# A change to a kernel

A Trainium2 kernel in raw Bass. Each change is traced through the code before it is run; then its result is given, and at the end why.

## The inputs

From the reference program:

~~~python
D_MODEL = 1024
BATCH = 1
SEQ = 256
DEPTH = 1
DEC_BATCH = 8
DEC_SEQ = 1
PAST_LEN = 2048
PAGE_SIZE = 128
A_GROUPS = ((128, 1), (512, 4), (2048, 16))
N_A_GROUPS = len(A_GROUPS)
A_HEADS = 8
A_HEAD_DIM = 64
A_ROT_DIM = A_HEAD_DIM // 4
A_BAND = 128
A_SCALE = A_HEAD_DIM ** -0.5
ROPE_THETA = 500000.0
R_HEADS = 4
R_QK_DIM = D_MODEL // R_HEADS
R_V_DIM = 2 * R_QK_DIM
R_CHUNK = 128
R_THETA = 10000.0
D_FF = ((8 * D_MODEL // 3 + 127) // 128) * 128
EPS = 1e-6
NEG = -1e30
A_QKV_W = N_A_GROUPS * A_HEADS * A_HEAD_DIM
R_QK_W = R_HEADS * R_QK_DIM
R_V_W = R_HEADS * R_V_DIM
SPLIT_SIZES = (A_QKV_W, A_QKV_W, A_QKV_W, R_QK_W, R_QK_W, R_V_W, R_V_W, D_MODEL, D_MODEL)
SPLIT_POINTS = tuple(sum(SPLIT_SIZES[:i + 1]) for i in range(len(SPLIT_SIZES) - 1))
D_IN = sum(SPLIT_SIZES)
kernel_name = 'hybrid_dilated_retention_macaron_step'
_drawn_inputs = setup_inputs
def setup_inputs(seed: int = 0) -> dict:
    key = jax.random.key(seed)
    ks = jax.random.split(key, 19)
    f32 = jnp.float32
    def nrm(k, shape, scale):
        return jax.random.normal(k, shape, f32) * scale
    def gain(k, n):
        return 1.0 + 0.05 * jax.random.normal(k, (DEPTH, n), f32)
    kv_tail = (2, A_HEADS, A_HEAD_DIM)
    return {
        'x_prompt': nrm(ks[0], (BATCH, SEQ, D_MODEL), 1.0),
        'x_sample': nrm(ks[1], (DEC_BATCH, DEC_SEQ, D_MODEL), 1.0),
        'cache_kv_a0': nrm(ks[2], (DEPTH, DEC_BATCH, min(A_GROUPS[0][0], PAST_LEN)) + kv_tail, 1.0),
        'cache_kv_a1': nrm(ks[3], (DEPTH, DEC_BATCH, min(A_GROUPS[1][0], PAST_LEN)) + kv_tail, 1.0),
        'cache_kv_a2': nrm(ks[4], (DEPTH, DEC_BATCH, min(A_GROUPS[2][0], PAST_LEN)) + kv_tail, 1.0),
        'state_ret': nrm(ks[5], (DEPTH, DEC_BATCH, R_HEADS, R_QK_DIM, R_V_DIM), 0.5),
        'ffn1_norm': gain(ks[6], D_MODEL),
        'ffn1_in': nrm(ks[7], (DEPTH, D_MODEL, 2 * D_FF), D_MODEL ** -0.5),
        'ffn1_out': nrm(ks[8], (DEPTH, D_FF, D_MODEL), D_FF ** -0.5),
        'mix_norm': gain(ks[9], D_MODEL),
        'w_in': nrm(ks[10], (DEPTH, D_MODEL, D_IN), D_MODEL ** -0.5),
        'a_q_norm': gain(ks[11], A_HEAD_DIM),
        'a_k_norm': gain(ks[12], A_HEAD_DIM),
        'w_pa': nrm(ks[13], (DEPTH, A_HEADS * A_HEAD_DIM, D_MODEL), (A_HEADS * A_HEAD_DIM) ** -0.5),
        'w_pb': nrm(ks[14], (DEPTH, R_V_W, D_MODEL), R_V_W ** -0.5),
        'w_o': nrm(ks[15], (DEPTH, D_MODEL, D_MODEL), D_MODEL ** -0.5),
        'ffn2_norm': gain(ks[16], D_MODEL),
        'ffn2_in': nrm(ks[17], (DEPTH, D_MODEL, 2 * D_FF), D_MODEL ** -0.5),
        'ffn2_out': nrm(ks[18], (DEPTH, D_FF, D_MODEL), D_FF ** -0.5),
    }
def setup_inputs(seed=0):
    import zlib
    import numpy as np
    out = dict(_drawn_inputs(seed))
    spreads = {}
    factors = {'a_q_norm': 8.0, 'ffn2_norm': 3.014}
    for name, (base, spread) in spreads.items():
        noise = np.random.default_rng([zlib.crc32(name.encode()), seed]).standard_normal(out[name].shape)
        drawn = base * np.exp(spread * noise) if base else spread * noise
        out[name] = jnp.asarray(drawn.astype(out[name].dtype))
    for name, factor in factors.items():
        out[name] = (out[name] * factor).astype(out[name].dtype)
    return out
~~~

## The kernel

This version passes the check below. Parts that the changes do not touch are left out, as marked.

~~~python
from contextlib import ExitStack
import numpy as np
import concourse.bass as bass
from concourse import mybir
F32 = mybir.dt.float32
F32R = mybir.dt.float32r
ALU = mybir.AluOpType
ACT = mybir.ActivationFunctionType
AX = mybir.AxisListType
P = 128
D = 1024
KD = D // P
# ... lines 13 to 131 left out
def trunk_step(nc, xT, tables, gains, w16, w11, cache0, cache1, cache2, state_in,
               yT, kT_out, v_out, ret_out, kv0_out, kv1_out, kv2_out, state_out):
    caches, kv_outs = (cache0, cache1, cache2), (kv0_out, kv1_out, kv2_out)
    with ExitStack() as ctx:
# ... lines 136 to 917 left out
                last = nc.tensor.transpose(bank6[0:B, i * P:(i + 1) * P], qk[:, AT + 4 * n + i, S:T], ident)
            last.then_inc(qks_psum, 1)
        def act_samples_rows(act, n):
            act.wait_ge(qks_psum, n + 1)
            nc.scalar.activation(k_own_rows(n), bank6[0:B], ACT.Copy).then_inc(qks_out, 1)
        def by_parity(tokens):
            return tokens.rearrange("p (i c) -> p c i", c=2)
        def att_blocks(qb):
            wide, narrow = [(0, 0), (0, 1)], [(1, qb), (2, qb)]
            return narrow + wide if qb else wide + narrow
        def pe_scores(pe, i):
            pair, qb = i // 2, i % 2
            if i:
                pe.wait_ge(att_masked, 2 * i)
            else:
                pe.wait_ge(out_of["act"], p_gb.out0 + KD)
            at_ = (S * qb, S - S * qb, S - S * qb + P)
            for n in range(G):
                for r in range(2):
                    rows = slice(r * AE, (r + 1) * AE)
                    t = 4 * n + pair
                    keys = by_parity(qk[rows, AT + t, 0:S])
                    out = att4[:, r, at_[n]:at_[n] + (P if n else S)]
                    last = nc.tensor.matmul(out, qk[rows, t, qb:S:2], keys[:, qb] if n else keys, start=True, stop=True)
            last.then_inc(att_scores, 1)
        def dve_scores(dve, i, r):
            qb, n = i % 2, 2 * i + r
            dve.wait_ge(att_scores, i + 1)
            if i:
                dve.wait_ge(att_turned, n - 1)
            nc.vector.tensor_tensor_reduce(prob[r][:], att4[:, r], const("mask")[:, S * qb:S * qb + 2 * S], 1.0, LOWEST,
                                           ALU.add, ALU.max, att_m[:, r, 0:1]).then_inc(att_masked, 1)
            dve.wait_ge(att_masked, n + 1)
            nc.vector.tensor_scalar(att_m[:, r, 1:2], att_m[:, r, 0:1], -SCALE, None,
                                    ALU.mult).then_inc(att_negmax, 1)
            if r:
                dve_sum_inverse(dve, i, 0)
        def act_exp(act, i, r):
            act.wait_ge(att_negmax, 2 * i + r + 1)
            nc.scalar.activation(prob[r][:], prob[r][:], ACT.Exp, bias=att_m[:, r, 1:2], scale=SCALE,
                                 accum_out=att_m[:, r, 2:3]).then_inc(att_exp, 1)
        def dve_sum_inverse(dve, i, r):
            dve.wait_ge(att_exp, 2 * i + r + 1)
            nc.vector.reciprocal(att_m[:, r, 3:4], att_m[:, r, 2:3]).then_inc(att_inv, 1)
        def act_prob(act, i, r):
            act.wait_ge(att_inv, 2 * i + r + 1)
            nc.scalar.activation(prob[r][:], prob[r][:], ACT.Copy, scale=att_m[:, r, 3:4]).then_inc(att_prob, 1)
        def pe_turn(pe, i, r):
            pe.wait_ge(att_prob, 2 * i + r + 1)
            if r:
                pe.wait_ge(att_copied[0], i + 1)
            elif i:
                pe.wait_ge(att_copied[1], i)
            for n in range(4):
                last = nc.tensor.transpose(bank5[:, n * P:(n + 1) * P], prob[r][:, n * P:(n + 1) * P], ident)
            last.then_inc(att_turned, 1)
        def act_turned(act, i):
            act.wait_ge(att_turned, 2 * i + 1)
            if i:
                act.wait_ge(att_pv, i)
            nc.scalar.activation(probT[:, 0], bank5[:], ACT.Copy).then_inc(att_copied[0], 1)
        def dve_turned(dve, i):
            dve.wait_ge(att_turned, 2 * i + 2)
            if i:
                dve.wait_ge(att_pv, i)
            nc.vector.tensor_copy(probT[:, 1], bank5[:]).then_inc(att_copied[1], 1)
        def pe_pv(pe, i):
            pair = i // 2
            for r in range(2):
                pe.wait_ge(att_copied[r], i + 1)
            if i:
                pe.wait_ge(att_out, i)
            for n, (g, kb) in enumerate(att_blocks(i % 2)):
                for r in range(2):
                    c = g * AW + (2 * pair + r) * AE
                    last = nc.tensor.matmul(bank4[r * AE:(r + 1) * AE, 0:P], v_tok[:, kb, c:c + AE],
                                            probT[:, r, n * P:(n + 1) * P], start=n == 0, stop=n == 3)
            last.then_inc(att_pv, 1)
        def act_pv(act, i):
            pair, qb = i // 2, i % 2
# ... lines 998 to 1004 stand in the diff
            if n < ITEMS:
                sp.wait_ge(key_sum, 2 * n + 2)
            else:
                sp.wait_ge(dec_v_done, n - ITEMS + 1)
        def kv_landed(n):
            return sum(32 if m < ITEMS else 128 for m in range(n % 3, n + 1, 3))
        def sp_kv_load(sp, n):
            if n >= 3:
                kv_used(sp, n - 3)
            c, g = n % ITEMS // G, n % G
            dil = GROUPS[g][1]
            for half in range(2):
                buffer = kv_buffer(n, half)
                if n < ITEMS:
                    rows = caches[g][4 * c:4 * c + 4].rearrange("b w c -> (b w) c").rearrange(
                        "(p k d) c -> p k d c", k=4, d=dil)
                    sp.dma_start(buffer[:], rows[:, 2 * half:2 * half + 2, 0, 0:AW]).then_inc(kv_in[n % 3], 16)
                else:
                    two = caches[g][4 * c + 2 * half:4 * c + 2 * half + 2].rearrange("b (p k d) c -> k p b d c", k=4, d=dil)
                    for k in range(4):
                        sp.dma_start(buffer[32 * k:32 * k + 32], two[k, :, :, 0, AW:2 * AW]).then_inc(kv_in[n % 3], 16)
        def pool_pack(pool):
            nc.gpsimd.memset(q_pack[:], 0.0).then_inc(q_packed, 1)
            pool.wait_ge(q_packed, 1)
            pool.wait_ge(qks_done, 1)
            nc.gpsimd.memset(scoreT[:], 0.0).then_inc(q_packed, 1)
            for g in range(G):
                to = q_pack[:].rearrange("p n (j i) -> p n j i", j=4)[:, :, :, 2 * g:2 * g + 2]
                nc.gpsimd.tensor_copy(to, qk[:, 4 * g:4 * g + 4, S:T].rearrange("p n (c j) -> p n j c", c=2)).then_inc(q_packed, 1)
            nc.gpsimd.tensor_tensor(own_prod[:], qk[:, 0:AT, S:T], qk[:, AT:2 * AT, S:T], ALU.mult).then_inc(q_packed, 1)
        def pool_pad(pool):
            pool.wait_ge(small_step, 4)
            nc.gpsimd.memset(dec_pT[:], 0.0).then_inc(q_packed, 1)
        def pe_q_rows(pe):
            pe.wait_ge(q_packed, 2 + G)
            pe.wait_ge(state_new, 2 * STATES)
            for n in range(4):
                last = nc.tensor.transpose(bank6[:, n * P:(n + 1) * P], q_pack[:, n], ident)
            last.then_inc(q_rows, 1)
        def pe_own_score(pe):
            pe.wait_ge(os_out, 1)
            pe.wait_ge(q_packed, 3 + G)
            for t in range(AT):
                a = 2 * (AT - 1 - t)
                for j in range(4):
                    last = nc.tensor.matmul(bank7[32 * j:32 * j + 32, 0:2], head[:, a:a + 32], own_prod[:, t, j:B:4],
                                            start=t == 0, stop=t == AT - 1)
            last.then_inc(own_scored, 1)
        def spread_buffer(i):
            return q_wide[1 - i if i < 2 else 1 if i == 2 else 0]
        def dve_key_spread(dve, i):
            if i == 0:
                dve.wait_ge(q_rows, 1)
            if i >= 2:
                dve.wait_ge(key_mul, (2, 4, 8, 10)[i - 2])
            c, g = i // G, i % G
            nc.vector.stream_shuffle(spread_buffer(i)[:], bank6[:], [2 * g + c] * 32).then_inc(key_spread, 1)
        def key_product(eng, ops, i, half):
            eng.wait_ge(kv_in[i % 3], kv_landed(i))
            eng.wait_ge(key_spread, i + 1)
            if i:
                eng.wait_ge(key_mul, 2 * i + half)
            elif half:
                eng.wait_ge(key_mul, 1)
            keys = kv_buffer(i, half)
            ops.tensor_tensor(keys[:], keys[:], spread_buffer(i)[:].unsqueeze(1).to_broadcast([P, 2, AW]),
                              ALU.mult).then_inc(key_mul, 1)
        def dve_key_product(dve, i, half):
            key_product(dve, nc.vector, i, half)
        def pool_key_product(pool, i, half):
            key_product(pool, nc.gpsimd, i, half)
        def dve_key_sum(dve, i, half):
            dve.wait_ge(key_mul, 2 * i + half + 1)
            if i == 0:
                dve.wait_ge(q_packed, 2)
            if i == G and half == 0:
                dve.wait_ge(soft_step, 1)
            g = i % G
            to = scoreT[:].rearrange("p (k x) -> p k x", k=4)[:, 2 * half:2 * half + 2, AH * g:AH * g + AH]
            nc.vector.tensor_reduce(to, kv_buffer(i, half)[:].rearrange("p k (h e) -> p k h e", h=AH), AX.X,
# ... lines 1085 to 1109 left out
            nc.scalar.activation(pR[:, c, 0:P + 1], pR[:, c, 0:P + 1], ACT.Exp, bias=dec_m[:, c, 3:4], scale=SCALE,
                                 accum_out=dec_m[:, c, 4:5]).then_inc(soft_exp, 1)
        def dve_soft_sum(dve, c):
            at_ = SOFT * c + 7 + (c == 0)
            dve.wait_ge(soft_exp, c + 1)
            m = dec_m[:, c]
            nc.vector.stream_shuffle(m[:, 5:6], m[:, 4:5], TURN).then_inc(soft_step, 1)
            nc.vector.stream_shuffle(m[:, 6:7], m[:, 4:5], TURN2).then_inc(soft_step, 1)
            dve.wait_ge(soft_step, at_ + 2)
            nc.vector.scalar_tensor_tensor(m[:, 0:1], m[:, 5:6], m[:, 4:5], m[:, 6:7], ALU.add, ALU.add).then_inc(soft_step, 1)
            dve.wait_ge(soft_step, at_ + 3)
            nc.vector.reciprocal(m[:, 0:1], m[:, 0:1]).then_inc(soft_step, 1)
            dve.wait_ge(soft_step, at_ + 4)
            nc.vector.tensor_scalar(pR[:, c, 0:P + 1], pR[:, c, 0:P + 1], m[:, 0:1], None, ALU.mult).then_inc(dec_dve, 1)
            dve.wait_ge(dec_dve, 2 * c + 1)
            if c:
                dve.wait_ge(dec_pe, 1)
            nc.vector.tensor_scalar(dec_diag[:], const("own_pick"), pR[:, c, P:P + 1], None, ALU.mult).then_inc(dec_dve, 1)
        def pe_dec_turn(pe, c):
            pe.wait_ge(dec_dve, 2 * c + 2)
            if c:
                pe.wait_ge(dec_out, 2)
            nc.tensor.transpose(bank7[:, P:2 * P], pR[:, c, 0:P], ident)
            rsel = TABLES["rsel"][0]
            nc.tensor.matmul(bank7[0:32 * G, 2 * P:2 * P + 4 * AH], tab[:, rsel + 4 - 4 * c:rsel + 4 - 4 * c + 32 * G],
                             dec_diag[:], start=True, stop=True).then_inc(dec_pe, 1)
        def act_dec_turn(act, c):
            act.wait_ge(dec_pe, c + 1)
            if c:
                act.wait_ge(dec_v_done, G)
            else:
                act.wait_ge(q_packed, 4 + G)
            nc.scalar.activation(dec_pT[:, 0:P], bank7[:, P:2 * P], ACT.Copy).then_inc(dec_act, 1)
            nc.scalar.activation(dec_own[0:32 * G, c], bank7[0:32 * G, 2 * P:2 * P + 4 * AH], ACT.Copy).then_inc(dec_act, 1)
        def pe_dec_v(pe, i):
            c, g = i // G, i % G
            if g == 0:
                pe.wait_ge(dec_act, 2 * c + 2)
            n = ITEMS + i
            pe.wait_ge(kv_in[n % 3], kv_landed(n))
            for j in range(4):
                a = 32 * j + AH * g
                last = nc.tensor.matmul(bank7[32 * j:32 * j + 32, :], dec_pT[:, a:a + 32], kv_buffer(n, j // 2)[:, j % 2],
                                        start=g == 0, stop=g == G - 1)
            last.then_inc(dec_v_done, 1)
        def dve_dec_own_rows(dve, c):
            dve.wait_ge(dec_v_done, G * (c + 1))
            if c:
                dve.wait_ge(dec_gathered, 1)
            nc.vector.tensor_tensor(v_own[:].rearrange("p (h e) -> p h e", h=AH),
                                    bank7[:].rearrange("p (h e) -> p h e", h=AH),
                                    const("own_head").unsqueeze(2).to_broadcast([P, AH, AE]),
                                    ALU.mult).then_inc(v_own_done, 1)
        def pe_dec_gather(pe, c):
            pe.wait_ge(v_own_done, c + 1)
            pe.wait_ge(vs_out, AT)
            for n in range(4):
                nc.tensor.matmul(bank7[:, 8 * n:8 * n + 8], v_s[:, n * P:(n + 1) * P],
                                 dec_own[0:32 * G, c, 8 * n:8 * n + 8], start=n == 0, stop=False, skip_group_check=True)
            for n in range(4):
                last = nc.tensor.matmul(bank7[:, 8 * n:8 * n + 8], v_own[:, n * P:(n + 1) * P],
                                        const("own_seq"), start=False, stop=n == 3, skip_group_check=True)
            last.then_inc(dec_gathered, 1)
        def dve_dec_out(dve, c):
            dve.wait_ge(dec_gathered, c + 1)
            for r in range(2):
                rows = slice(r * AE, (r + 1) * AE)
                nc.vector.tensor_copy(oa[rows, :, S + 4 * c:S + 4 * c + 4],
                                      bank7[rows, 0:32].rearrange("p (n r b) -> p n r b", n=4, r=2)[:, :, r]
                                      ).then_inc(dec_out, 1)
        fi1, fo1, p_qr, p_kr, p_vr, p_gr, p_qk, p_v, p_gb, p_pb, p_ga, p_pa, p_wo, fi2, fo2 = phases
        SPREAD_AT = {18 + u: u for u in range(AT // 2)}
        SPREAD_AT.update({28 + u: AT // 2 + u for u in range(AT // 2)})
        PAIR_STEP = 6
        STATE_TURN = {s: [slot for slot in (s - 2, s - 1) if slot in STATE_SLOT] for s in range(2, 3 * AT - 3, 2)}
        STATE_TURN[3 * AT - 3] = [3 * AT - 4]
        V_TURNED = {t: t - 4 for t in range(4, AT)}
        V_LAST = 4
        ATT_AT = 5
        ATT = AH
# ... lines 1190 to 1201 stand in the diff
        block = ctx.enter_context(nc.Block())
        @block.sync
        def _(sp):
            for n in range(4):
                two = slice(2 * n, 2 * n + 2)
                sp.dma_start(x[:, two], xT[:, two]).then_inc(x_in[n], 16)
                if n == 0:
                    sp.dma_start(gain[:], gains).then_inc(gain_in, 16)
            for n in range(1, HI_RING):
                load(sp, n)
            sp.dma_start(tab[:, 0:EARLY], tables[:, 0:EARLY]).then_inc(const_in, 16)
            for n in range(HI_RING, RAW_RING):
                load(sp, n)
            sp.wait_ge(pe_half, 1)
            sp.dma_start(tab[:, EARLY:], tables[:, EARLY:]).then_inc(tab_in, 16)
            ROWS = 256
            pieces = []
            for g in (2, 1, 0):
                n = caches[g].shape[0] * caches[g].shape[1]
                src = caches[g].rearrange("b w c -> (b w) c")
                dst = kv_outs[g].rearrange("b w c -> (b w) c")
                for a in range(0, n, ROWS):
                    if a + ROWS < n:
                        pieces.append((dst, src, a, ROWS))
                    else:
                        pieces += [(dst, src, a, ROWS - 16), (dst, src, a + ROWS - 16, 15)]
            def roll(sp, c):
                dst, src, a, rows = pieces[c]
                sp.dma_start(dst[a:a + rows], src[a + 1:a + 1 + rows]).then_inc(rolled, 16)
            first = 4 * (fi1.quads + fo1.quads) // 3
            for c in range(first):
                sp.wait_ge(pe_half, 3 * c + 2)
                roll(sp, c)
            done = first
            def roll_more(sp, n):
                nonlocal done
                for _ in range(n):
                    if done < len(pieces):
                        roll(sp, done)
                        done += 1
            def ret_store(sp, h):
                if h:
                    sp.wait_ge(ret_stored, 16 * h)
                sp.wait_ge(snew_out, 2 * h + 2)
                sp.dma_start(ret_out[h].rearrange("(p r) e -> p (r e)", r=2),
                             s_new[h % 2][:].rearrange("p r e -> p (r e)")).then_inc(ret_stored, 16)
            for q in range(p_qr.q0, p_gr.q0):
                for j in range(0, 4, 2):
                    sp.wait_ge(pe_half, 4 * q + j)
                    roll_more(sp, j // 2 + q % 2 * (1 - j // 2))
            sp.wait_ge(rr_done, 2 * RH)
            sp.wait_ge(rr_pool, 6 * RH)
            for n in range(4):
                sp_state_load(sp, n)
            for h in range(RH):
                sp_state_store(sp, 2 * h)
                if h in (1, 2):
                    sp_state_load(sp, 2 * h + 3)
                roll_more(sp, 1)
                if h == RH - 1:
                    sp.wait_ge(ret_stored, 16 * (RH - 1))
                    sp_state_load(sp, 10)
                sp_state_store(sp, 2 * h + 1)
                ret_store(sp, h)
                if h < 2:
                    sp_state_load(sp, 2 * h + 4)
                if h == 2:
                    for n in (8, 9):
                        sp_state_load(sp, n)
            for n in (11, 12):
                sp_state_load(sp, n)
            for n in range(8, STATES):
                sp_state_store(sp, n)
                if n == 9:
                    sp.wait_ge(ob_done, RH)
                    for later in range(13, 16):
                        sp_state_load(sp, later)
                ahead = n + 6 if n < 23 else n + 3
                if n >= 10 and ahead < STATES and (n < 23 or n >= 26):
                    sp_state_load(sp, ahead)
# ... lines 1282 to 1311 left out
        def _(act):
# ... lines 1313 to 1461 left out
            for i in range(16):
                if i == 0:
                    nc.scalar.activation(att_m[:, 0, 0:1], ones[:, 0:1], ACT.Exp)
                if i in SOFT_EXP:
                    act_soft_exp(act, SOFT_EXP[i])
# ... lines 1467 to 1494 left out
        def _(dve):
# ... lines 1496 to 1591 left out
            def dec_steps(u):
                if u in KEY_SPREAD:
                    dve_key_spread(dve, KEY_SPREAD[u])
                for n in KEY_PRODUCT.get(u, ()):
                    dve_key_product(dve, n // 2, n % 2)
                for n in KEY_SUM.get(u, ()):
                    dve_key_sum(dve, n // 2, n % 2)
                if u in SOFT_MAX:
                    dve_soft_max(dve, SOFT_MAX[u])
                if u in SOFT_SUM:
                    dve_soft_sum(dve, SOFT_SUM[u])
# ... lines 1603 to 1678 left out
        def _(pool):
# ... lines 1680 to 1709 left out
            for i in range(ITEMS):
# ... lines 1711 to 1713 left out
                for half in range(2):
                    if i in ON_POOL:
# ... lines 1716 to 1938 left out
~~~

## The check

Each version is built for the chip and then run in the instruction-level simulator with its race detector on. The run must end, and the outputs must be finite and agree with the reference within bounds. A version can fail by a data race, a semaphore race, a deadlock, NaN or inf, wrong values, a read of memory that it has not written, or a refusal by the build. The simulator fills memory that was never written with NaN and refuses most reads of bytes that still belong to an earlier tile.

## Change 1, to the kernel above

~~~diff
--- before.py
+++ after.py
@@ -998,7 +998,7 @@
             act.wait_ge(att_pv, i + 1)
             nc.scalar.activation(oa[:, pair, qb:S:2], bank4[:, 0:P], ACT.Copy).then_inc(att_out, 1)
         ITEMS = 2 * G
-        ON_POOL = (1, 2, 3, 4, 5)
+        ON_POOL = ()
         def kv_buffer(n, half):
             return kv[2 * (n % 3) + half]
         def kv_used(sp, n):
@@ -1190,12 +1190,12 @@
         DEC_TURN = {6: 0, 14: 1}
         DEC_V = {9: (0, 1), 11: (2,), 16: (3, 4), 17: (5,)}
         DEC_GATHER = {13: 0, 19: 1}
-        KEY_SPREAD = {-8: 0, -7: 1, -4: 2, -1: 3, 4: 4, 6: 5}
-        KEY_PRODUCT = {-6: (0,), -5: (1,)}
-        KEY_SUM = {-6: (0,), -5: (1,), -3: (2,), -2: (3,), 0: (4,), 1: (5,), 3: (6,), 4: (7,), 6: (8, 9), 8: (10, 11)}
-        SOFT_MAX = {1: 0, 9: 1}
-        SOFT_EXP = {2: 0, 10: 1}
-        SOFT_SUM = {3: 0, 11: 1}
+        KEY_SPREAD = {-8: 0, -6: 1, -4: 2, -1: 3, 2: 4, 4: 5}
+        KEY_PRODUCT = {-7: (0,), -6: (1,), -5: (2,), -4: (3,), -2: (4,), -1: (5,), 1: (6,), 2: (7,), 3: (8,), 4: (9,), 6: (10, 11)}
+        KEY_SUM = {-7: (0,), -6: (1,), -5: (2,), -4: (3,), -2: (4,), -1: (5,), 1: (6,), 2: (7,), 3: (8,), 4: (9,), 6: (10, 11)}
+        SOFT_MAX = {0: 0, 8: 1}
+        SOFT_EXP = {1: 0, 9: 1}
+        SOFT_SUM = {2: 0, 10: 1}
         OWN_ROWS = {12: 0, 18: 1}
         DEC_OUT = {13: 0, 19: 1}
         OA_SPLIT = {4: (0,), 5: (1, 2), 6: (3,)}
~~~

### Trace

1. The diff, hunk by hunk.
- `ON_POOL` goes from `(1, 2, 3, 4, 5)` to `()`. It touches who issues products 2 to 11, the `kv` buffers, `q_wide`, and increments of `key_mul`.
- `KEY_SPREAD`: spread 1 moves from -7 to -6, spread 4 from 4 to 2, spread 5 from 6 to 4. It touches `q_wide`, `bank6` reads, `key_spread`, and waits on `key_mul`.
- `KEY_PRODUCT`: all twelve halves are now issued by the vector engine.
- `KEY_SUM`: every sum now shares a slot with its product. It touches `scoreT` and `key_sum`.
- `SOFT_MAX`, `SOFT_EXP` and `SOFT_SUM` each move one slot earlier. They touch `soft_step`, `soft_exp`, `dec_dve`.

2. `ON_POOL`. The pool loop reads `for half in range(2): if i in ON_POOL:`. With an empty tuple the guarded body never runs. The printed helper for the pool is `pool_key_product`, which calls `key_product(pool, nc.gpsimd, i, half)`. Lines 1711 to 1713 and 1716 onward are left out, so the rest of that loop is not visible. What the printed code shows is that `key_mul` is incremented only at the end of `key_product`: `ALU.mult).then_inc(key_mul, 1)`. The count must also be exact, since product 2i+half waits for `key_mul` of 2i+half. So `key_mul` counts finished product halves.

After the change every one of those increments comes from the vector queue. Operand legality: `tensor_tensor` with two SBUF inputs is already what product 0 does there, with the same shapes. That closes legality.

3. The order inside one slot. `dec_steps(u)` is printed: first `if u in KEY_SPREAD: dve_key_spread(...)`, then the products, then the sums, then `dve_soft_max`, then `dve_soft_sum`. So where a spread and a product share a slot, the spread, with its waits, stands ahead of the product on the vector queue. The call sites of `dec_steps` are left out; the tables only make sense with u rising.

4. Waits of the spreads: `if i >= 2: dve.wait_ge(key_mul, (2, 4, 8, 10)[i - 2])`. Buffers from `spread_buffer`: item 0 uses `q_wide[1]`, item 1 `q_wide[0]`, item 2 `q_wide[1]`, items 3, 4 and 5 all `q_wide[0]`. So spread 2 waits for item 0 (2 halves), spread 3 for item 1 (4), spread 4 for item 3 (8), spread 5 for item 4 (10). Each wait protects the right buffer, so write-after-read on `q_wide` is ordered.

5. First trips by hand, all on the vector queue.
- u = -8: spread 0 waits `q_rows` 1; `key_spread` becomes 1.
- u = -7: product 0 needs `key_spread` 1 and `kv_in[0]`; `key_mul` becomes 1. Sum 0 waits `key_mul` 1.
- u = -6: spread 1 (`key_spread` 2, no `key_mul` wait); product 1 waits `key_mul` 1, then makes it 2; sum 1.
- u = -5: product 2 needs `key_spread` 2 and `key_mul` 2; `key_mul` 3; sum 2.

Can product 2 start before its spread? Spread 1 stands at -6, so no.

6. Middle trips.
- u = -4: spread 2 waits `key_mul` 2, and it is 3, so it goes on; `key_spread` 3. Product 3 brings `key_mul` to 4; sum 3.
- u = -2: product 4 needs `key_spread` 3 and `key_mul` 4; `key_mul` 5; sum 4.
- u = -1: spread 3 waits `key_mul` 4, already 5; `key_spread` 4. Product 5 brings 6; sum 5.
- u = 0: soft max 0, after sums 0 to 5. Its own lines are left out.
- u = 1: product 6 needs `key_spread` 4, `key_mul` 6 and `kv_in[0]`; `key_mul` 7. Sum 6 waits `soft_step` 1, which soft max 0 at slot 0 precedes.

7. Slot 2. Does spread 4 find its count? At u = 2, `KEY_SPREAD[2]` is 4, so `dve.wait_ge(key_mul, 8)` is queued. Products issued so far are 0 to 6, seven halves, so `key_mul` is 7. The eighth is product 7, and `KEY_PRODUCT` gives `2: (7,)`, which `dec_steps(2)` issues after the spread. The vector queue takes its instructions in order (the Trainium skill's PSUM page calls the vector queue strict FIFO), so product 7 stays behind the wait that needs it. No other printed line increments `key_mul`, and the pool, formerly the source of products 6 and 7, is excluded by `ON_POOL = ()`. The vector engine waits for itself.

8. Was this wait met before the change? Spread 4 then stood at slot 4 and products 6 and 7 ran on the pool's own queue, which advanced regardless of the vector queue. Moving them removes that independent source. That settles why the constant 8 was harmless before.

9. Spread 5 has the same shape. At u = 4 it waits `key_mul` 10. Products before it are 0 to 7 and product 8 at slot 3, which gives 9. Product 9 is `4: (9,)`, again after the spread in the same slot. It would block too, were slot 2 passed.

10. Other places. The loads: `kv_used` waits `key_sum` 2n+2 for item n, so load 3 waits for 2, reached at u = -6, and load 5 waits for 6, reached at u = -1; no cycle there. Product 10 and sum 10 at slot 6 share a slot with 11: products 10 and 11 run before sums 10 and 11, on separate halves, so that is sound. The soft steps: soft exp 0 at activation slot 1 follows soft max at slot 0, and soft sum 0 at slot 2 comes after spread 4, so it never runs.

11. Weighing. The fault of step 7 holds on every schedule: a count of 7 against a wait for 8, with the missing increment queued behind the wait. No earlier printed access is unordered. The other engines then stall, one of them on `key_sum`, and the run should not end. A hidden second source of `key_mul` is the only escape, and the exact-count waits speak against it. The forecast is a deadlock.

Verdict before the run: it deadlocks (chance of passing: 3 in 100).

### Result

The version deadlocked.

~~~text
DeadlockException: Deadlock detected!
simulate(): machine quiescent with 21 timeline(s) still parked — deadlock:
  core 0 I-10698: parked on SemWait { wait: SyncWait { sync_type: semaphore, id: 123, ant_name: Some("lo_done"), wait_mode: sem_ge_imm, wait_value: Some(177), wait_reg: None }, receive_overhead_ns: 12 }
  core 0 I-2202: parked on SemWait { wait: SyncWait { sync_type: semaphore, id: 239, ant_name: Some("att_negmax"), wait_mode: sem_ge_imm, wait_value: Some(1), wait_reg: None }, receive_overhead_ns: 8 }
  core 0 I-4183: parked on SemWait { wait: SyncWait { sync_type: semaphore, id: 225, ant_name: Some("key_mul"), wait_mode: sem_ge_imm, wait_value: Some(8), wait_reg: None }, receive_overhead_ns: 7 }
  core 0 I-456: parked on SemWait { wait: SyncWait { sync_type: semaphore, id: 226, ant_name: Some("key_sum"), wait_mode: sem_ge_imm, wait_value: Some(8), wait_reg: None }, receive_overhead_ns: 0 }
  core 0 I-5354: parked on SemWait { wait: SyncWait { sync_type: semaphore, id: 250, ant_name: Some("merge_hi"), wait_mode: sem_ge_imm, wait_value: Some(1), wait_reg: None }, receive_overhead_ns: 35 }
[cut]
~~~

## Trying a fix

Steps 7 and 9 found this fault. I-4183, parked on `key_mul` for 8, fits spread 4, with product 7 queued behind it; the `key_sum` wait for 8 fits load 6. The message is cut. Spread 4 must follow product 7 and precede 8; spread 5 must fall between 9 and 10.

~~~diff
--- before.py
+++ after.py
@@ -1191,5 +1191,5 @@
         DEC_V = {9: (0, 1), 11: (2,), 16: (3, 4), 17: (5,)}
         DEC_GATHER = {13: 0, 19: 1}
-        KEY_SPREAD = {-8: 0, -6: 1, -4: 2, -1: 3, 2: 4, 4: 5}
+        KEY_SPREAD = {-8: 0, -6: 1, -4: 2, -1: 3, 3: 4, 6: 5}
         KEY_PRODUCT = {-7: (0,), -6: (1,), -5: (2,), -4: (3,), -2: (4,), -1: (5,), 1: (6,), 2: (7,), 3: (8,), 4: (9,), 6: (10, 11)}
         KEY_SUM = {-7: (0,), -6: (1,), -5: (2,), -4: (3,), -2: (4,), -1: (5,), 1: (6,), 2: (7,), 3: (8,), 4: (9,), 6: (10, 11)}
~~~

At slot 3 `key_mul` has 8 before spread 4, and product 8 follows. At slot 6 it has 10 before spread 5, and products 10 and 11 follow. The buffer waits stay, and all products remain on the vector queue. The remaining risk is the earlier soft steps: soft sum 0 at slot 2 was hidden behind the blocked spread, and its order against attention rests on left-out lines. Moving max, exp and sum together makes a pass likely. Chance of passing: 84 in 100.

The patched version passed the check.

The pass confirms that the moved spreads no longer block and that the earlier soft steps fit. No run tested spread 5 alone, and the patched version was not run on a chip. The patch cures the fault: both waits stand behind the increments they count. It gives up part of the change: spread 4 comes one slot earlier than in the original instead of two, and spread 5 returns to slot 6. The soft-step risk was a guess at left-out lines, stated as such.

## Why change 1 failed

In the original kernel products 2 to 11 ran on the pool's own queue, which did not hold the waits of the spreads. The rule, from the code, is that a wait must not precede an increment it needs on one queue; the strict in-order vector queue comes from the Trainium skill's PSUM page. A chip would therefore hang too (not run).

The trace in hindsight. The forecast was right. Step 7 decided it and holds. Step 9's second fault follows from the same count and was never reached in the failing run, so the message neither shows nor denies it; the patched version mends it as well. Step 8 says too much in writing that the pool's queue "advanced regardless of the vector queue": `key_product` also waits on `key_spread`, which the vector queue increments. Products 6 and 7 needed only spread 3, issued at slot -1, so they did not wait for spread 4. Steps 2, 3, 6 and 10 rested on left-out lines: the rest of the pool loop, the calls of `dec_steps`, and the lines of soft max and the waits of soft exp. The parked `key_mul` wait settles the doubt of step 11 about a hidden increment. The wait that step 11 named, `key_sum`, is in the printed part of the message.

To carry over. When work moves from another engine's queue onto the queue that holds a wait for it, or when such a wait moves within its queue, count the increments issued earlier in that queue, including the order inside one slot. Add those that other queues can still make while it waits, and compare the sum with each wait value.
